# A change to a kernel

A Trainium2 kernel in raw Bass. Each change is traced through the code before it is run; then its result is given, and at the end why.

## The inputs

From the reference program:

~~~python
D_MODEL = 1024
BATCH = 1
SEQ = 256
DEPTH = 2
MEM_LEN = 256
MLA_HEADS = 8
MLA_NOPE = 64
MLA_ROPE = 32
MLA_V = 64
Q_LORA = 384
KV_LORA = 256
ROPE_THETA = 10000.0
Q_BLOCK = 128
HG_HEADS = 4
HG_KDIM = 128
HG_VDIM = 128
HG_CHUNK = 64
MEM_HEADS = 4
MEM_HDIM = 128
D_FF = 2816
N_BRANCH = 3
NORM_EPS = 1e-6
MLA_QK = MLA_NOPE + MLA_ROPE
HG_K = HG_HEADS * HG_KDIM
HG_V = HG_HEADS * HG_VDIM
MEM_W = MEM_HEADS * MEM_HDIM
IN_SPLITS = (Q_LORA, KV_LORA, MLA_ROPE, HG_K, HG_K, HG_V, HG_V, MEM_W, N_BRANCH * D_MODEL)
D_IN = sum(IN_SPLITS)
HEAD_DIM = 64
NSA_HEADS = 8
NSA_GROUPS = 2
CMP_BLOCK = 32
CMP_STRIDE = 16
CMP_HIDDEN = 256
SEL_BLOCK = 64
SEL_TOPK = 8
NSA_WINDOW = 512
SWA_HEADS = 8
SWA_GROUPS = 2
SWA_WINDOW = 128
FOX_HEADS = 8
FOX_GATE_BIAS = 3.0
REL_BUCKETS = 32
REL_MAX_DIST = 128
LN_EPS = 1e-5
DN_ALPHA = (2 * DEPTH) ** 0.25
DN_BETA = (8 * DEPTH) ** -0.25
W_A = NSA_HEADS * HEAD_DIM
KV_A = NSA_GROUPS * HEAD_DIM
W_B = SWA_HEADS * HEAD_DIM
def setup_inputs(seed=0):
    out = dict(first_inputs(seed))
    for name, value in second_inputs(seed + 1).items():
        if name != "x":
            out[name + "_2"] = value
    return out
def setup_inputs(seed=0):
    import zlib
    import numpy as np
    out = dict(_drawn_inputs(seed))
    spreads = {}
    factors = {'ffn1_norm': 4.455,
     'mix_norm': 3.771,
     'q_lat_norm': 8.0,
     'kv_lat_norm': 8.0,
     'hg_out_norm': 6.675,
     'mem_norm': 8.0,
     'ffn2_norm': 4.956,
     'final_norm': 2.764,
     'cmp_pe_k_2': 8.0,
     'cmp_pe_v_2': 7.47,
     'cmp_k_w1_2': 3.446,
     'cmp_k_w2_2': 3.462,
     'swa_sinks_2': 8.0,
     'fox_b_f_2': 64.0,
     'b_gate_2': 64.0}
    for name, (base, spread) in spreads.items():
        noise = np.random.default_rng([zlib.crc32(name.encode()), seed]).standard_normal(out[name].shape)
        drawn = base * np.exp(spread * noise) if base else spread * noise
        out[name] = __import__('jax').numpy.asarray(drawn.astype(out[name].dtype))
    for name, factor in factors.items():
        out[name] = (out[name] * factor).astype(out[name].dtype)
    return out
~~~

## The kernel

This version passes the check below. Parts that the changes do not touch are left out, as marked.

~~~python
from contextlib import ExitStack, contextmanager
import numpy as np
import concourse.bass as bass
from concourse import mybir
F32 = mybir.dt.float32
F32R = mybir.dt.float32r
I32 = mybir.dt.int32
ALU = mybir.AluOpType
ACT = mybir.ActivationFunctionType
AX = mybir.AxisListType.X
ALL = slice(None)
P = 128
S = 256
TT = S // P
D = 1024
KD = D // P
# ... lines 17 to 21 left out
PIECE = 1024
R = 4
PIECES = 220
# ... lines 25 to 38 stand in the diff
class Signal:
    def __init__(self, name, sem, book, places):
        self.name, self.sem, self.book, self.places = name, sem, book, places
        self.count = [0] * len(ITERATIONS)
        self.labels = {}
    def up(self, label=None, by=1):
        r = self.places["made in"]
        self.count[r] += by
        if label is not None:
            assert (r, label) not in self.labels, (self.name, label)
            self.labels[r, label] = self.count[r]
        return self.sem, by
    def value(self, v):
        old = self.book.get(self.name)
        r, it = self.places["made in"], self.places["iteration"]
        if old is None:
            return self.sem, 1
        count = old[0]
        base = sum(n * c for n, c in zip(ITERATIONS[:r], count[:r])) + v
        if isinstance(it, int) or not count[r]:
            return self.sem, base
        return self.sem, it * count[r] + base
    def after(self, label):
        old = self.book.get(self.name)
        if old is None:
            return self.sem, 1
        return self.value(old[1][self.places["made in"], label])
# ... lines 66 to 81 left out
        sem = self.ctx.enter_context(self.nc.semaphore("s_" + name.replace(" ", "_")))
# ... lines 83 to 99 left out
def emit(nc, a, book):
# ... lines 101 to 103 left out
    mem_dram = nc.dram_tensor("memory_transposed", (P, KD * S), F32).ap()
    with ExitStack() as ctx:
        sig = Signals(nc, ctx, book, places)
        def sb(name, shape, dt=F32):
            return ctx.enter_context(nc.sbuf_tensor(name, shape, dt))
# ... lines 109 to 120 left out
        xT = (sb("xT_upper", [P, KD, S], F32R), sb("xT_rest", [P, KD, S], F32R))
        G = sb("G", [P, 24, S])
# ... lines 123 to 125 left out
        OT = sb("OT", [P, 3, 4, S])
        par = sb("par", [P, NP_COLS])
# ... lines 128 to 130 left out
        st = sb("st", [P, 148])
        ident, CM, ones = cst[:, 0:128], cst[:, 128:384], cst[:, 384:640]
        invf, sgn, half = cst[:, 640:641], cst[:, 641:642], cst[:, 642:650]
        cmask, flip = cst[:, 680:710], cst[:, 712:840]
# ... lines 135 to 141 stand in the diff
        used = [0]
# ... lines 143 to 154 left out
        QM = take(4, S)
        KM = take(4, S)
        QH, KH, GC = (OT[:, i, :, :] for i in range(3))
# ... lines 158 to 160 left out
        VH = take(TT, 512)
        VX = take(TT, 512)
        GH = take(TT, 512)
        cT = take(5, S)
# ... lines 165 to 186 left out
        VT = take(TT, 416)
        VF = take(TT, 512)
        CB = take(TT, 8, 15)
        CF = take(2, S)
# ... lines 191 to 193 left out
        ZB = scf[:, 512:992].rearrange("p (a b) -> p a b", a=16)
        HC = scf[:, 992:1052].rearrange("p (a b) -> p a b", a=2)
# ... lines 196 to 203 left out
        def fill(eng, bank, label):
            bank_of[places["made in"], label] = bank
            sem, v = sig[bank + " read"].value(sig[bank + " full"].count[places["made in"]])
            if not (isinstance(v, int) and v <= 0):
                eng.wait_ge(sem, v)
            return BANK[bank]
        def full(label):
            return sig[bank_of[places["made in"], label] + " full"].after(label)
        def filled(label):
            return sig[bank_of[places["made in"], label] + " full"].up(label)
        def at(label):
            return BANK[bank_of[places["made in"], label]]
        def read(label):
            return sig[bank_of[places["made in"], label] + " read"].up(label)
        def taken(label):
            bank, old = bank_of[places["made in"], label], book.get(bank_of[places["made in"], label] + " full")
            return sig[bank + " read"].value(old[1][places["made in"], label] if old else 1)
# ... lines 221 to 236 left out
        def emptied(h):
            r = h % R
            return sig[f"place {r} emptied"].sem, number() * PASSES + (h // R + 1)
        def gates(place):
# ... lines 241 to 248 stand in the diff
            if h < R:
# ... lines 250 to 260 left out
        def _(pe):
            state = {"piece": 0, "free": [], "A": 0}
            def mm(out, lhsT, rhs, start, stop, up=None):
                i = pe.matmul(out, lhsT, rhs, start=start, stop=stop)
                if up is not None:
                    i.then_inc(*up)
                elif state["free"]:
                    h = state["free"].pop(0)
                    i.then_inc(*(sig["parts used"].up(h) if width(h) else (sig[f"place {h % R} emptied"].sem, 1)))
            def product(out, lhsT, rhs, start, stop, up=None):
                which = [(0, 0)] if len(lhsT) == 1 else [(0, 0), (0, 1), (1, 0)]
                for n, (a_, b_) in enumerate(which):
                    last = n == len(which) - 1
                    mm(out, lhsT[a_], rhs[b_], start and n == 0, stop and last, up if last else None)
            def piece():
                h = state["piece"]
                state["piece"] += 1
                if width(h):
                    pe.wait_ge(*emptied(h))
                    return upper[:, h % R, :], rest[:, h % R, :]
                pe.wait_ge(*loaded(h))
                return (ring[:, h % R, :],)
            def free():
                state["free"].append(state["piece"] - 1)
            def cut(parts, *index):
                return tuple(p[index] for p in parts)
            def shaped(parts, n, pattern, **kw):
                return tuple(p[:, 0:n].rearrange(pattern, **kw) for p in parts)
# ... lines 289 to 291 left out
            def next_a():
                state["A"] ^= 1
                return f"A{state['A'] ^ 1}"
            def turn(bank, label, tiles, src_ready=None):
                if src_ready is not None:
                    pe.wait_ge(*src_ready)
                out = fill(pe, bank, label)
                at_col = 0
                for n, t in enumerate(tiles):
                    i = pe.transpose(out[0:t.shape[1], at_col:at_col + P], t, ident)
                    at_col += P
                i.then_inc(*filled(label))
# ... lines 304 to 312 left out
            def features(label, n_tiles, rhs, kt, w, m=P, ready=None):
                if ready is not None:
                    pe.wait_ge(*ready)
                for n in range(0, n_tiles, 2):
                    lab = (label, n // 2)
                    out = fill(pe, next_a(), lab)
                    for j in range(2):
# ... lines 320 to 339 stand in the diff
                outs = [fill(pe, banks[t], (label, t)) for t in range(TT)]
# ... lines 341 to 350 left out
            def ffn(f, xlabel):
# ... lines 352 to 356 left out
                def up(j):
                    lab = ("ab", f, j)
                    out = fill(pe, f"A{j % 2}", lab)
                    for v in range(2):
                        s = shaped(piece(), PIECE, "p (k c) -> p k c", k=KD)
                        for k in range(KD):
                            product(out[:, v * S:(v + 1) * S], cut(s, ALL, k), cut(xT, ALL, k),
                                    k == 0, k == KD - 1, filled(lab) if v == 1 and k == KD - 1 else None)
                        free()
# ... lines 366 to 377 left out
                for j in range(FT):
                    up(j)
                    if j:
# ... lines 381 to 387 stand in the diff
                    w = keys(qt) * P
# ... lines 389 to 400 left out
                def rest(n):
                    hb, qt = todo[n]
                    for kt in range(keys(qt)):
# ... lines 404 to 409 stand in the diff
                        pe.wait_ge(*taken(("pt", name, hb, qt, kt)))
                    for j in range(4):
                        for kt in range(keys(qt)):
                            mm(out[:, j * dv:(j + 1) * dv], PT[:, n % 2, kt, j, :], v(4 * hb + j, kt),
                               kt == 0, kt == keys(qt) - 1,
                               filled(lab) if j == 3 and kt == keys(qt) - 1 else None)
                scores(*todo[0])
# ... lines 417 to 423 stand in the diff
                    turn(f"T{qt}", ("ot", name, qt), [O[:, qt, j * P:(j + 1) * P] for j in range(4)], ready(qt))
# ... lines 425 to 447 left out
            with region(pe, PREP):
                pe.wait_ge(sig["consts"].sem, 16)
                turn_x(xn, ("mem",), lambda tt: sig["scaled"].after(("mem", tt)))
            with region(pe, BLOCK1):
                state["piece"] = 0
# ... lines 453 to 458 stand in the diff
                for k in range(KD):
                    s = piece()
# ... lines 461 to 468 left out
                by_features("mq", 2)
                by_features("hq", 2)
# ... lines 471 to 477 stand in the diff
                    turn("T0", ("cT", t, 0), [cn[:, t, j * P:(j + 1) * P] for j in range(3)])
                    turn("T1", ("cT", t, 1), [cn[:, t, j * P:(j + 1) * P] for j in range(3, 5)])
                for h in range(2):
                    pe.wait_ge(*taken(("cT", 1, h)))
# ... lines 482 to 489 left out
                for t in range(TT):
                    out = fill(pe, next_a(), ("uv", t))
                    for k in range(2):
# ... lines 493 to 501 stand in the diff
                for t in range(TT):
# ... lines 503 to 508 left out
                for i in range(8):
# ... lines 510 to 519 left out
                    else:
                        lab = ("level", i, 0)
                        out = fill(pe, next_a(), lab)
                        for h in range(4):
                            mm(out[:, h * P:(h + 1) * P], tl[:, h, 0:P], tl[:, h, P:S], True, True,
# ... lines 525 to 530 stand in the diff
                for t in range(TT):
# ... lines 532 to 547 left out
                    pe.wait_ge(*taken(("uv", t)))
# ... lines 549 to 564 stand in the diff
                ffn(1, ("norm", 2))
                leave_last()
            with region(pe, BETWEEN):
                pe.wait_ge(*sig["rel tables"].value(16 * 3))
# ... lines 569 to 580 left out
            with region(pe, BLOCK2):
# ... lines 582 to 598 left out
                for z in ("k", "v"):
# ... lines 600 to 617 stand in the diff
                    if z == "k":
# ... lines 619 to 654 left out
                attention("slc", 2, qa, lambda h, w: KS[:, h // 4, h % 2, 0:w],
# ... lines 656 to 672 stand in the diff
# ... lines 673 to 676 left out
        def _(sp):
            sp.dma_start(memraw, a["mem"].rearrange("(t p) d -> p t d", p=P)).then_inc(sig["mem loaded"].sem, 16)
# ... lines 679 to 693 left out
        def _(pool):
# ... lines 695 to 697 left out
            def norm_power(i):
                for tt in range(TT):
                    pool.wait_ge(*sig["variance"].after((i, tt)))
                    pool.tensor_tensor(st[:, 8 + tt:9 + tt], st[:, tt:tt + 1], half[:, 0:1], ALU.pow)\
                        .then_inc(*sig["rstd"].up((i, tt)))
# ... lines 703 to 705 left out
            def load_rows(q):
                pool.dma_start(lnr, rows_of(q)).then_inc(*sig["rows"].up(by=16))
# ... lines 708 to 719 left out
            def until(h):
                ahead(pool, state, h, split)
            with region(pool, PREP):
                p = a["pos"]
                pool.dma_start(posi, bass.AP(p.tensor, p.offset, [[0, P], [1, S]])).then_inc(sig["positions"].sem, 16)
                pool.dma_start(flatten(MASK), a["masks"]).then_inc(sig["masks"].sem, 16)
                pool.wait_ge(sig["consts"].sem, 16)
                norm_power("mem")
# ... lines 728 to 759 stand in the diff
                    pool.wait_ge(*sig[f"T{h} read"].value(0))
                pool.dma_start(scf[0:32, 0:1024], a["onehots"]).then_inc(*sig["rel tables"].up(by=16))
                pool.dma_start(relb, a["relb"]).then_inc(*sig["rel tables"].up(by=16))
                pool.dma_start(relmask, a["relmask"]).then_inc(*sig["rel tables"].up(by=16))
                for z in (KS, KW, KB, KF):
                    v = z.rearrange("p a b c -> p (a b c)")
# ... lines 766 to 772 stand in the diff
                pool.wait_ge(*sig["rel stored"].value(16))
                pool.dma_start(BR, bass.AP(rel_dram.tensor, rel_dram.offset + 1, [[1, P], [512, 16], [1, S]]))\
                    .then_inc(*sig["bias"].up(by=16))
            with region(pool, BLOCK2) as l:
                for h in range(2):
                    pool.wait_ge(*sig[f"T{h} read"].value(0))
                load_params(l + DEPTH)
                load_rows((l + DEPTH) * 3 + 1)
# ... lines 781 to 789 stand in the diff
                load_rows((l + DEPTH) * 3 + 3)
# ... lines 791 to 793 left out
        def _(dve):
# ... lines 795 to 799 left out
            tt_, ts_, stt_ = dve.tensor_tensor, dve.tensor_scalar, dve.scalar_tensor_tensor
# ... lines 801 to 810 left out
            def rests(label):
                for tt in range(TT):
                    for h in range(2):
# ... lines 814 to 816 left out
                        tt_(xT[1][v], at(lab).rearrange("p (q c) -> p q c", q=4), xT[0][v], ALU.subtract)\
# ... lines 818 to 824 stand in the diff
                        .then_inc(*sig["scaled"].up((i, tt)))
                rests(("norm", i))
# ... lines 827 to 888 left out
            def weigh(name, n, hb, qt, w, dv, sink, gate, first):
# ... lines 890 to 904 left out
                else:
# ... lines 906 to 919 stand in the diff
                weigh(name, n - 1, *todo[n - 1], width(todo[n - 1][1]), dv, sink, gate, first)
# ... lines 921 to 946 left out
            with region(dve, PREP):
# ... lines 948 to 974 left out
                for tt in range(TT):
                    for h in range(2):
                        lab = ("mem", tt, h)
                        dve.wait_ge(*full(lab))
                        dve.tensor_copy(memT[:, 4 * h:4 * h + 4, tt * P:(tt + 1) * P],
                                        at(lab).rearrange("p (q c) -> p q c", q=4)).then_inc(*read(lab))
                dve.wait_ge(sig["x loaded"].sem, 16)
# ... lines 982 to 995 stand in the diff
# ... lines 996 to 1043 left out
                for t in range(TT):
                    for h, (lo, n) in enumerate(((0, 3), (3, 2))):
                        lab = ("cT", t, h)
                        dve.wait_ge(*full(lab))
# ... lines 1048 to 1056 stand in the diff
                    tt_(QT[:, 2 * n:2 * n + 2, :], at(lab).rearrange("p (a b) -> p a b", a=2),
                        CS.unsqueeze(1).broadcast_to([P, 2, S]), ALU.mult).then_inc(*read(lab))
# ... lines 1059 to 1113 left out
                for t in range(TT):
                    lab = ("ho", t)
                    tt_(O[:, t, :].rearrange("p (h c) -> p h c", h=4), at(lab).rearrange("p (h c) -> p h c", h=4),
                        st[:, 8 + 4 * t:12 + 4 * t].unsqueeze(2).broadcast_to([P, 4, P]), ALU.mult).then_inc(*read(lab))
                    dve.wait_ge(*taken(lab))
# ... lines 1119 to 1130 stand in the diff
                hidden(1)
# ... lines 1132 to 1138 stand in the diff
                        .then_inc(*sig["x normed"].up(("final", tt)))
                dve.wait_ge(*sig["rel tables"].value(48))
# ... lines 1141 to 1258 left out
        def _(act):
# ... lines 1260 to 1285 left out
            def until(h):
                ahead(act, state, h, split)
# ... lines 1288 to 1303 left out
            def copy(lab, out, n=None, func=ACT.Copy, piece=None, **kw):
# ... lines 1305 to 1309 left out
                    src = src[0:out.shape[0], 0:out.shape[1] * out.shape[2]].rearrange("p (a b) -> p a b", a=out.shape[1])
# ... lines 1311 to 1320 stand in the diff
                    if n == 0:
                        act.wait_ge(*sig["half gate bias"].after(0))
                    act.wait_ge(*full(lab))
                    for j in range(2):
# ... lines 1325 to 1331 stand in the diff
                    if sink:
                        act.wait_ge(*sig["sink shifted"].after((name, hb, qt)))
# ... lines 1334 to 1336 left out
                    sc = Sc[:, n % 2, :, 0:kts * P]
# ... lines 1338 to 1346 stand in the diff
            with region(act, PREP):
                act.wait_ge(sig["mem loaded"].sem, 16)
# ... lines 1349 to 1356 left out
            with region(act, BLOCK1):
# ... lines 1358 to 1363 left out
                hidden(0)
# ... lines 1365 to 1372 stand in the diff
                    if b == 0:
                        for h in range(2):
                            act.wait_ge(*taken(("norm", 1, 1, h)))
# ... lines 1376 to 1422 stand in the diff
                uppers(("norm", 2))
# ... lines 1424 to 1430 left out
            with region(act, BLOCK2):
# ... lines 1432 to 1453 left out
                for z in ("k", "v"):
# ... lines 1455 to 1463 stand in the diff
                    go(sc, sc, ACT.Exp, sig["weights"].up(("cmp", qt)))
                gate_out(gates(("sc", 0)))
                for qt in range(TT):
                    for b in range(2):
# ... lines 1468 to 1477 stand in the diff
                uppers(("norm", 1))
# ... lines 1479 to 1482 left out
        for b in BANK:
            for r in range(len(ITERATIONS)):
                put, got = ({k[1] for k in sig[b + w].labels if k[0] == r} for w in (" full", " read"))
# ... lines 1486 to 1493 left out
def tiles(w, cols=None):
    w = w if cols is None else w[:, cols]
    return w.reshape(-1, P, w.shape[1]).transpose(1, 0, 2)
def stream(i):
    out = np.zeros((2 * DEPTH * PIECES + R, P, PIECE), np.float32)
    at = [0]
    def put(*parts):
        c = 0
        for v in parts:
            n = v[0].size
            out[at[0], :, c:c + n].reshape(v.shape, copy=False)[...] = v
            c += n
        at[0] += 1
    def by_columns(w, width=P):
        t = tiles(w)
        for c in range(0, w.shape[1], width):
            put(t[:, :, c:c + width])
    def by_rows(w, n):
        t = tiles(w)
        for k in range(0, t.shape[1], n):
            put(t[:, k:k + n])
    def ffn(w1, w2):
        t1, t2 = tiles(w1), tiles(w2)
        for j in range(FT):
            put(t1[:, :, j * P:(j + 1) * P])
            put(t1[:, :, F + j * P:F + (j + 1) * P])
            if j:
                put(t2[:, j - 1])
# ... lines 1522 to 1527 stand in the diff
            [0, *cuts[2:9]], [cuts[2], *cuts[3:]]))
# ... lines 1529 to 1540 left out
        q = np.concatenate([q, q[:, :, 80:96], q[:, :, 64:80]], 2).reshape(384, 1024)
# ... lines 1542 to 1550 stand in the diff
        by_rows(i["w_out"][l], 1)
        ffn(i["w_ffn2_in"][l], i["w_ffn2_out"][l])
        assert at[0] == (l + 1) * PIECES
    for l in range(DEPTH):
# ... lines 1555 to 1564 left out
        by_rows(np.concatenate([vs, vw, vb, ga, f], 1), 2)
# ... lines 1566 to 1578 stand in the diff
# ... lines 1579 to 1611 left out
    for qt in range(TT):
# ... lines 1613 to 1629 left out
def kernel(**inputs):
# ... lines 1631 to 1633 left out
# ... lines 1634 to 1641 stand in the diff
# ... lines 1642 to 1646 left out
~~~

## The check

Each version is built for the chip and then run in the instruction-level simulator with its race detector on. The run must end, and the outputs must be finite and agree with the reference within bounds. A version can fail by a data race, a semaphore race, a deadlock, NaN or inf, wrong values, a read of memory that it has not written, or a refusal by the build. The simulator fills memory that was never written with NaN and refuses most reads of bytes that still belong to an earlier tile. The race detector takes semaphore waits and drains, with what follows from them, as order. Queue order serves between TensorE's matmuls and transposes, except in the row-tile case below; on another engine it does not order a compute instruction's write after an earlier compute instruction's read, whatever the distance. It also counts as data races, when nothing orders them, two engines on one PSUM bank and 32-partition quadrant, reads included; two matmuls from different row tiles of one tiling mode into one bank and quadrant; and two Pool instructions in which different Q7 cores both read or both write the same 16 partitions, the cores being counted from each operand's start partition. A wait on an engine's compute instruction covers its earlier compute instructions. Most reads of SBUF or PSUM bytes last written under another tensor's name are refused, padding included.

## Change 1, to the kernel above

~~~diff
--- before.py
+++ after.py
@@ -25,14 +25,14 @@
 PASSES = PIECES // R
 FFN_PIECES = 3 * FT
 _FFN = [PIECE] * FFN_PIECES
-WIDTHS = [_FFN + [640] * 8 + [PIECE] * 26 + [0] * 14 + [PIECE] * 20 + [0] * 12 + [PIECE] * 8 + _FFN,
-          _FFN + [PIECE] * 18 + [832] * 4 + [PIECE] * 12 + [0] * 10 + [PIECE] * 24 + [0] * 12 + [PIECE] * 8 + _FFN]
+WIDTHS = [_FFN + [0] * 8 + [640] * 8 + [PIECE] * 26 + [0] * 6 + [PIECE] * 20 + [0] * 12 + [PIECE] * 8 + _FFN,
+          _FFN + [PIECE] * 18 + [832] * 4 + [PIECE] * 12 + [0, PIECE] * 8 + [PIECE] * 16 + [0] * 14 + [PIECE] * 8 + _FFN]
 AFTER_MIX = PIECES - FFN_PIECES
-FILL1 = {("level", 0): [2], ("level", 1): [3], ("level", 3): [4], ("level", 5): [5], ("level", 7): [6],
-         ("mla", 0): [7], ("mla", 1): [8], ("mla", 2): [9], ("mla", 3): [10], ("mem", 0): [11]}
-FILL2 = {("cmp out", 0): [0], ("sc", 0): [1], ("slc", 0): [2], ("slc", 1): [3], ("slc", 2): [4], ("slc", 3): [5],
-         ("win", 1): [6], ("win", 2): [7], ("win", 3): [8], ("swa", 1): [9], ("swa", 3): [10], ("fox", 1): [11]}
-assert sum(FILL1.values(), []) == list(range(2, 12)) and sum(FILL2.values(), []) == list(range(12))
+FILL1 = {("level", i): [4 + i] for i in range(8)} | {
+    ("ho", 0): [12, 13], ("mla", "start"): [14, 15, 16], ("mla", 0): [17], ("mla", 1): [18], ("mla", 2): [19],
+    ("mla", 3): [20], ("mem", "start"): [21], ("mem", 0): [22], ("mem", 1): [23]}
+FILL2 = {("sc", 0): [8, 9]} | {(("slc", "win", "swa", "fox")[n // 4], n % 4): [10 + n] for n in range(14)}
+assert sum(FILL1.values(), []) == list(range(4, 24)) and sum(FILL2.values(), []) == list(range(8, 24))
 assert PIECES % R == 0 and all(len(w) == PIECES for w in WIDTHS)
 NC_COLS = 128 + 256 + 256 + 40 + 32 + 128
 NP_COLS = 512
@@ -135,7 +135,7 @@
         lnr = G[:, 0:8, :].rearrange("p a b -> p (a b)").rearrange("p (a b) -> p a b", a=2)
         memraw = lnr
         xf = xn[:, :, :].rearrange("p a b -> p (a b)")
-        memTg = xf.rearrange("p (k t) -> p k t", k=KD)
+        memTg = OT[:, 0:2, :, :].rearrange("p a b c -> p (a b) c")
         cn = xf[:, 0:1280].rearrange("p (t n) -> p t n", t=2)
         ARENA = 15132
         arena = sb("arena", [P, ARENA])
@@ -241,8 +241,8 @@
             return (FILL1 if places["made in"] == BLOCK1 else FILL2).get(place, [])
         def gate_piece(n):
             if places["made in"] == BLOCK2:
-                return 111 + 2 * n
-            return 97 + 2 * n if n < 2 else 115 + 2 * (n - 2)
+                return 101 + 2 * n if n < 8 else 116 + n - 8
+            return 104 + n if n < 4 else 114 + n - 4
         def width(h):
             return PIECE if h >= PIECES else WIDTHS[places["made in"] == BLOCK2][h]
         def parts_free(h):
@@ -320,20 +320,28 @@
                         for k in range(kt):
                             mm(out[0:m, j * S:(j + 1) * S], w(n + j, k), rhs(k), k == 0, k == kt - 1,
                                filled(lab) if j == 1 and k == kt - 1 else None)
-            def by_features(label, banks, rhs=None, bank=None):
+            def by_features(label, banks, rhs=None):
                 rhs = xT if rhs is None else rhs
-                for n in range(banks) if isinstance(banks, int) else banks:
+                for n in range(banks):
                     lab = (label, n)
-                    out = fill(pe, bank(n) if bank else next_a(), lab)
+                    out = fill(pe, next_a(), lab)
                     for j in range(2):
                         s = shaped(piece(), PIECE, "p (k c) -> p k c", k=KD)
                         for k in range(KD):
                             product(out[:, j * S:(j + 1) * S], cut(s, ALL, k), cut(rhs, ALL, k), k == 0, k == KD - 1,
                                     filled(lab) if j == 1 and k == KD - 1 else None)
                         free()
-            def gate(banks):
-                by_features("gate", banks, bank=lambda n: f"Y{2 + n % 2}")
-                assert not banks or state["piece"] == gate_piece(banks[-1]) + 1
+            def gate(pieces):
+                for n in pieces:
+                    lab, j = ("gate", n // 2), n % 2
+                    if j == 0:
+                        state["gate bank"] = fill(pe, f"Y{2 + n // 2 % 2}", lab)
+                    assert state["piece"] == gate_piece(n)
+                    s = shaped(piece(), PIECE, "p (k c) -> p k c", k=KD)
+                    for k in range(KD):
+                        product(state["gate bank"][:, j * S:(j + 1) * S], cut(s, ALL, k), cut(xT, ALL, k),
+                                k == 0, k == KD - 1, filled(lab) if j == 1 and k == KD - 1 else None)
+                    free()
             def by_tokens(label, width, lhs=None, also=None):
                 lhs = xT if lhs is None else lhs
                 banks = [next_a(), next_a()]
@@ -381,7 +389,7 @@
                         down(j - 1)
                 down(FT - 1)
                 state["A"] = 0
-            def attention(name, hbs, q, k, v, dv, causal, extra=None):
+            def attention(name, hbs, q, k, v, dv, causal, extra=None, between=None):
                 todo = [(hb, qt) for hb in range(hbs) for qt in range(TT)]
                 keys = lambda qt: TT if (qt or not causal) else 1
                 def scores(hb, qt):
@@ -404,6 +412,7 @@
                         turn(f"T{kt}", ("pt", name, hb, qt, kt),
                              [Sc[:, n % 2, j, kt * P:(kt + 1) * P] for j in range(4)],
                              sig["weights"].after((name, hb, qt)))
+                    gate(gates((name, n)))
                     lab = ("o", name, hb, qt)
                     out = fill(pe, f"Y{n % 2}", lab)
                     for kt in range(keys(qt)):
@@ -417,7 +426,10 @@
                 for n in range(len(todo)):
                     if n + 1 < len(todo):
                         scores(*todo[n + 1])
-                    gate(gates((name, n)))
+                    if n == 0:
+                        gate(gates((name, "start")))
+                        if between is not None:
+                            between()
                     rest(n)
             def turn_o(name, ready):
                 for qt in range(TT):
@@ -453,6 +465,9 @@
                 assert not state["free"]
                 turn_x(xn, ("norm", 0), lambda tt: sig["scaled"].after((0, tt)))
                 ffn(0, ("norm", 0))
+                pe.wait_ge(*sig["memory scaled"].after(0))
+                by_features("mk", 2, rhs=(memTg,))
+                by_tokens("mv", 512, lhs=(memTg,))
                 turn_x(xn, ("norm", 1), lambda tt: sig["scaled"].after((1, tt)))
                 wait_xT(("norm", 1))
                 outs = [fill(pe, f"Y{b}", ("c", b)) for b in range(4)]
@@ -471,7 +486,7 @@
                 by_features("hf", 2)
                 by_tokens("hi", 512)
                 by_tokens("hgate", 512)
-                gate([0, 1])
+                gate(range(4))
                 for t in range(TT):
                     pe.wait_ge(*taken(("c", t)))
                     pe.wait_ge(*taken(("c", 2 + t)))
@@ -493,9 +508,6 @@
                         mm(out, cT[:, 3 + k, t * P:(t + 1) * P], s[:, k, :], k == 0, k == 1,
                            filled(("uv", t)) if k == 1 else None)
                 free()
-                pe.wait_ge(*sig["memory scaled"].after(0))
-                by_features("mk", 2, rhs=(memTg,))
-                by_tokens("mv", 512, lhs=(memTg,))
                 pe.wait_ge(*sig["recurrence keys"].after(0))
                 for i in range(2):
                     pe.wait_ge(*taken(("hq", i)))
@@ -525,6 +537,7 @@
                                filled(lab) if h == 3 else None)
                 if state["A"]:
                     state["A"] = 0
+                gate(gates(("ho", 0)))
                 pe.wait_ge(*taken(("level", 7, 0)))
                 for t in range(TT):
                     pe.wait_ge(*taken(("hi", t)))
@@ -549,16 +562,17 @@
                 pe.wait_ge(*sig["rotary keys"].after(0))
                 attention("mla", 2, lambda h, qt: QT[:, h, qt * P:(qt + 1) * P], lambda h, w: KT[:, h, 0:w],
                           lambda h, kt: VM[:, kt, h * 64:(h + 1) * 64], 64, True)
-                turn_o("mla", lambda qt: taken(("o", "mla", 1, qt)))
-                for t in range(TT):
-                    turn(f"T{t}", ("ot", "hg", t), [GH[:, t, j * P:(j + 1) * P] for j in range(4)],
-                         sig["recurrence out"].after(t))
+                def turn_both():
+                    turn_o("mla", lambda qt: taken(("o", "mla", 1, qt)))
+                    for t in range(TT):
+                        turn(f"T{t}", ("ot", "hg", t), [GH[:, t, j * P:(j + 1) * P] for j in range(4)],
+                             sig["recurrence out"].after(t))
                 for n in range(2):
                     pe.wait_ge(*taken(("mq", n)))
                     pe.wait_ge(*taken(("mk", n)))
                     pe.wait_ge(*taken(("mv", n)))
                 attention("mem", 1, lambda h, qt: QM[:, h, qt * P:(qt + 1) * P], lambda h, w: KM[:, h, 0:w],
-                          lambda h, kt: VX[:, kt, h * P:(h + 1) * P], P, False)
+                          lambda h, kt: VX[:, kt, h * P:(h + 1) * P], P, False, between=turn_both)
                 turn_o("mem", lambda qt: taken(("o", "mem", 0, qt)))
                 merge()
                 turn_x(xn, ("norm", 2), lambda tt: sig["scaled"].after((2, tt)))
@@ -600,18 +614,13 @@
                     pe.wait_ge(*sig["blocks"].after(z))
                     for m in range(2):
                         out = fill(pe, next_a(), ("cmp", z, m))
-                        for lp in range(16):
-                            if lp % 8 == 0:
-                                s, = shaped(piece(), PIECE, "p (l c) -> p l c", l=8)
-                            mm(out[:, 0:30], s[:, lp % 8, :], ZB[:, lp, :], lp == 0, lp == 15,
-                               filled(("cmp", z, m)) if lp == 15 else None)
-                            if lp % 8 == 7:
-                                free()
-                    if z == "v":
-                        for _ in range(2):
-                            piece()
+                        for q in range(2):
+                            s, = shaped(piece(), PIECE, "p (l c) -> p l c", l=8)
+                            for lp in range(8):
+                                mm(out[:, 0:30], s[:, lp, :], ZB[:, 8 * q + lp, :], q == 0 and lp == 0, q == 1 and lp == 7,
+                                   filled(("cmp", z, m)) if q == 1 and lp == 7 else None)
                             free()
-                        gate(gates(("cmp out", 0)))
+                            gate([4 * (z == "v") + 2 * m + q])
                     for m in range(2):
                         pe.wait_ge(*taken(("cmp", z, m)))
                     out = fill(pe, "Y1", ("cmp out", z))
@@ -656,17 +665,20 @@
                           lambda h, kt: VT[:, kt, (h // 4) * 64:(h // 4 + 1) * 64], 64, True)
                 attention("win", 2, qa, lambda h, w: KW[:, h // 4, h % 2, 0:w],
                           lambda h, kt: VT[:, kt, 128 + (h // 4) * 64:128 + (h // 4 + 1) * 64], 64, True)
-                turn_o("nsa", lambda qt: taken(("o", "win", 1, qt)))
                 attention("swa", 2, lambda h, qt: QB[:, h // 2, qt * P:(qt + 1) * P],
                           lambda h, w: KB[:, h // 4, h % 2, 0:w],
-                          lambda h, kt: VT[:, kt, 256 + (h // 4) * 64:256 + (h // 4 + 1) * 64], 64, True)
-                turn_o("swa", lambda qt: taken(("o", "swa", 1, qt)))
+                          lambda h, kt: VT[:, kt, 256 + (h // 4) * 64:256 + (h // 4 + 1) * 64], 64, True,
+                          between=lambda: turn_o("nsa", lambda qt: taken(("o", "win", 1, qt))))
                 pe.wait_ge(*sig["decay sums"].after(0))
                 attention("fox", 2, lambda h, qt: QF[:, h // 2, qt * P:(qt + 1) * P],
                           lambda h, w: KF[:, h // 2, h % 2, 0:w],
                           lambda h, kt: VF[:, kt, h * 64:(h + 1) * 64], 64, True,
                           extra=lambda h, qt, w: ((CF[:, 0, qt * P:(qt + 1) * P], ident[:, h:h + 1].broadcast_to([P, w])),
-                                                  (ident[:, h:h + 1].broadcast_to([P, P]), CF[:, 1, 0:w])))
+                                                  (ident[:, h:h + 1].broadcast_to([P, P]), CF[:, 1, 0:w])),
+                          between=lambda: turn_o("swa", lambda qt: taken(("o", "swa", 1, qt))))
+                for _ in range(2):
+                    piece()
+                    free()
                 turn_o("fox", lambda qt: taken(("o", "fox", 1, qt)))
                 merge()
                 turn_x(x, ("norm", 1), lambda tt: sig["x normed"].after((1, tt)))
@@ -728,32 +740,33 @@
                 for h in range(2):
                     pool.wait_ge(*taken(("mem", 1, h)))
                 pool.dma_start(mem_dram, flatten(memT)).then_inc(*sig["memory stored"].up(by=16))
+                load_rows(0)
                 until(0)
             with region(pool, BLOCK1) as l:
                 for h in range(2):
                     pool.wait_ge(*sig[f"T{h} read"].value(0))
-                load_rows(l * 3 + 1)
                 load_params(l)
+                pool.wait_ge(sig["memory stored"].sem, 16)
+                pool.dma_start(OT[:, 0:2, :, :].rearrange("p a b c -> p (a b c)"), mem_dram)\
+                    .then_inc(*sig["memory back"].up(by=16))
                 state["split"] = R
                 norm_power(0)
                 pool.wait_ge(*sig["scaled"].after((0, 1)))
-                load_rows(l * 3 + 2)
+                load_rows(l * 3 + 1)
                 until(FFN_PIECES - 1)
                 norm_power(1)
-                until(FFN_PIECES + 7)
+                pool.wait_ge(*sig["scaled"].after((1, 1)))
+                load_rows(l * 3 + 2)
+                until(FFN_PIECES + 15)
                 power("latent", 4)
-                until(gate_piece(1))
-                for h in range(2):
-                    pool.wait_ge(*full(("cT", 1, h)))
-                pool.tensor_tensor(st[:, 126:127], half[:, 0:1], half[:, 0:1], ALU.subtract)
-                pool.wait_ge(*sig["memory stored"].value(0))
-                pool.dma_start(xf, mem_dram).then_inc(*sig["memory back"].up(by=16))
-                until(gate_piece(max(sum((FILL1.get(("level", i), []) for i in range(8)), []))))
+                until(gate_piece(FILL1["ho", 0][-1]))
                 power("recurrence", 8)
+                until(AFTER_MIX - 8)
+                pool.wait_ge(*sig["merged"].after("all"))
                 until(AFTER_MIX - 2)
-                pool.wait_ge(*sig["merged"].after("all"))
+                norm_power(2)
+                pool.wait_ge(*sig["scaled"].after((2, 1)))
                 load_rows(l * 3 + 3)
-                norm_power(2)
                 until(PIECES)
             with region(pool, BETWEEN):
                 for h in range(2):
@@ -766,7 +779,6 @@
                     pool.memset(v, 0.0).then_inc(*sig["cleared"].up())
                 for z in (KC, CF):
                     pool.memset(z.rearrange("p a b -> p (a b)"), 0.0).then_inc(*sig["cleared"].up())
-                load_rows(0)
                 norm_power("final")
                 pool.wait_ge(*sig["rel summed"].after(0))
                 pool.dma_start(rel_dram, relsum).then_inc(*sig["rel stored"].up(by=16))
@@ -781,9 +793,10 @@
                 state["split"] = R
                 until(FFN_PIECES - 1)
                 norm_power(0)
-                until(AFTER_MIX - 2)
+                until(AFTER_MIX - 8)
                 pool.wait_ge(*sig["merged"].after("all"))
                 load_rows((l + DEPTH) * 3 + 2)
+                until(AFTER_MIX - 2)
                 norm_power(1)
                 for h in range(2):
                     pool.wait_ge(*taken(("norm", 1, 1, h)))
@@ -818,7 +831,7 @@
                             .then_inc(*read(lab))
             def rms(i):
                 norm_variance(i)
-                dve.wait_ge(*sig["rows"].value(16 * (i + 1)))
+                dve.wait_ge(*sig["rows"].value(16 * i))
                 for tt in range(TT):
                     dve.wait_ge(*sig["rstd"].after((i, tt)))
                     stt_(xn[:, tt, :], x[:, tt, :], st[:, 8 + tt:9 + tt], lnr[:, 0, :], ALU.mult, ALU.mult)\
@@ -906,14 +919,18 @@
                     tmp = sil[:, 0, :].rearrange("p (j c) -> p j c", j=4)
                     link(tt_(tmp, src, rb, ALU.mult))
                     tt_(o, o, tmp, ALU.add).then_inc(*read(lab))
-            def attention(name, hbs, dv, causal, scale, bias, before, sink=None, gate=None, first=True):
+            def attention(name, hbs, dv, causal, scale, bias, before, sink=None, gate=None, first=True,
+                          between=None):
                 todo = [(hb, qt) for hb in range(hbs) for qt in range(TT)]
                 width = lambda qt: S if (qt or not causal) else P
-                if before is not None:
-                    for t in range(TT):
-                        dve.wait_ge(*full(("ot", before, t)))
                 for n, (hb, qt) in enumerate(todo):
                     soften(name, n, hb, qt, width(qt), scale, bias, sink)
+                    if n == 1:
+                        if before is not None:
+                            for t in range(TT):
+                                dve.wait_ge(*full(("ot", before, t)))
+                        if between is not None:
+                            between()
                     if n:
                         weigh(name, n - 1, *todo[n - 1], width(todo[n - 1][1]), dv, sink, gate, first)
                 n = len(todo)
@@ -982,14 +999,17 @@
                 dve.wait_ge(sig["masks"].sem, 16)
                 link(dve.memset(st[:, 125:126], 0.0))
             with region(dve, BLOCK1):
+                rms(0)
                 dve.wait_ge(*sig["params"].value(16))
-                rms(0)
                 b2 = par[:, 38:46]
                 m, e, s4, lb, oml = lbt[:, 0:4], lbt[:, 4:12], lbt[:, 12:16], lbt[:, 16:20], lbt[:, 20:24]
                 lg, zero = lbt[:, 24:32], lbt[:, 32:40]
                 link(tt_(m, b2[:, 0:4], b2[:, 4:8], ALU.max))
                 link(tt_(e[:, 0:4], b2[:, 0:4], m, ALU.subtract))
                 tt_(e[:, 4:8], b2[:, 4:8], m, ALU.subtract).then_inc(*sig["bounds"].up(0))
+                dve.wait_ge(*sig["memory back"].value(16))
+                tt_(memTg, memTg, par[:, 24:32].unsqueeze(2).broadcast_to([P, KD, S]), ALU.mult)\
+                    .then_inc(*sig["memory scaled"].up(0))
                 hidden(0)
                 dve.wait_ge(*sig["bounds made"].after(0))
                 link(tt_(s4, e[:, 0:4], e[:, 4:8], ALU.add))
@@ -1048,9 +1068,6 @@
                         tt_(cT[:, lo:lo + n, t * P:(t + 1) * P], at(lab)[:, 0:n * P].rearrange("p (q c) -> p q c", q=n),
                             par[:, 32 + lo:32 + lo + n].unsqueeze(2).broadcast_to([P, n, P]), ALU.mult)\
                             .then_inc(*read(lab))
-                dve.wait_ge(*sig["memory back"].value(16))
-                tt_(memTg, memTg, par[:, 24:32].unsqueeze(2).broadcast_to([P, KD, S]), ALU.mult)\
-                    .then_inc(*sig["memory scaled"].up(0))
                 for n in range(4):
                     lab = (("uq", n), 0)
                     dve.wait_ge(*full(lab))
@@ -1119,12 +1136,13 @@
                     dve.wait_ge(*taken(("hgate", t)))
                     tt_(GH[:, t, :], O[:, t, :], GH[:, t, :], ALU.mult).then_inc(*sig["recurrence out"].up(t))
                 attention("mla", 2, 64, True, 96.0 ** -0.5, causal_bias, None)
-                for t in range(TT):
-                    lab = ("ot", "hg", t)
-                    dve.wait_ge(*full(lab))
-                    ts_(OT[:, 1, :, t * P:(t + 1) * P], at(lab).rearrange("p (q c) -> p q c", q=4), par[:, 37:38], None,
-                        ALU.mult).then_inc(*read(lab))
-                attention("mem", 1, P, False, 128.0 ** -0.5, None, "mla")
+                def recurrence_turned():
+                    for t in range(TT):
+                        lab = ("ot", "hg", t)
+                        dve.wait_ge(*full(lab))
+                        ts_(OT[:, 1, :, t * P:(t + 1) * P], at(lab).rearrange("p (q c) -> p q c", q=4), par[:, 37:38],
+                            None, ALU.mult).then_inc(*read(lab))
+                attention("mem", 1, P, False, 128.0 ** -0.5, None, "mla", between=recurrence_turned)
                 merge(mergedA)
                 add_sums("mix")
                 rms(2)
@@ -1132,7 +1150,7 @@
                 add_sums(1)
             with region(dve, BETWEEN):
                 norm_variance("final")
-                dve.wait_ge(*sig["rows"].value(16))
+                dve.wait_ge(*sig["rows"].value(0))
                 for tt in range(TT):
                     dve.wait_ge(*sig["rstd"].after(("final", tt)))
                     stt_(x[:, tt, :], x[:, tt, :], st[:, 8 + tt:9 + tt], lnr[:, 0, :], ALU.mult, ALU.mult)\
@@ -1311,10 +1329,13 @@
                 else:
                     src = src[0:out.shape[0], 0:out.shape[1]]
                 go(out, src, func, read(lab), **kw)
-            def gate_out(banks):
-                for n in banks:
+            def gate_out(pieces):
+                for n in pieces:
+                    until(gate_piece(n))
+                    if n % 2 == 0:
+                        continue
+                    n = n // 2
                     lab = ("gate", n)
-                    until(gate_piece(n))
                     if places["made in"] == BLOCK1:
                         copy(lab, G[:, 2 * n:2 * n + 2, :], func=ACT.Tanh, scale=0.5)
                         continue
@@ -1325,7 +1346,8 @@
                         i = 2 * n + j
                         go(G[:, i, :], at(lab)[:, j * S:(j + 1) * S], ACT.Tanh, read(lab) if j else step(),
                            bias=st[:, 96 + i:97 + i], scale=0.5)
-            def attention(name, hbs, causal, sink=False):
+            def attention(name, hbs, causal, sink=False, between=None):
+                gate_out(gates((name, "start")))
                 todo = [(hb, qt) for hb in range(hbs) for qt in range(TT)]
                 for n, (hb, qt) in enumerate(todo):
                     kts = TT if (qt or not causal) else 1
@@ -1338,9 +1360,11 @@
                     if sink:
                         linked()
                     go(sc, sc, ACT.Exp, sig["weights"].up((name, hb, qt)))
-                    gate_out(gates((name, n)))
+                    if n == 0 and between is not None:
+                        between()
                     for kt in range(kts):
                         copy(("pt", name, hb, qt, kt), PT[:, n % 2, kt, :, :])
+                    gate_out(gates((name, n)))
             def turned(name, br):
                 for qt in range(TT):
                     copy(("ot", name, qt), OT[:, br, :, qt * P:(qt + 1) * P])
@@ -1365,8 +1389,12 @@
                 act.wait_ge(*sig["bounds"].after(1))
                 go(lb_g, lb_g, ACT.Ln, sig["bounds made"].up(1))
                 squares(1, x, after=("y", 0))
+                for n in range(2):
+                    copy(("mk", n), KM[:, 2 * n:2 * n + 2, :], piece=67 + 2 * n)
+                for t in range(TT):
+                    copy(("mv", t), VX[:, t, :], piece=73)
                 uppers(("norm", 1))
-                until(FFN_PIECES + 7)
+                until(FFN_PIECES + 15)
                 for b in range(4):
                     act.wait_ge(*full(("c", b)))
                     t, lo, hi = b % 2, (0, 384)[b // 2], (384, 640)[b // 2]
@@ -1376,47 +1404,44 @@
                     act.activation(cn[:, t, lo:hi], at(("c", b))[:, 0:hi - lo], ACT.Square,
                                    accum_out=st[:, 16 + b:17 + b]).then_inc(*sig["latent squares"].up(b))
                 for n in range(2):
-                    copy(("mq", n), QM[:, 2 * n:2 * n + 2, :], piece=77 + 2 * n)
+                    copy(("mq", n), QM[:, 2 * n:2 * n + 2, :], piece=85 + 2 * n)
                 for n in range(2):
-                    copy(("hq", n), QH[:, 2 * n:2 * n + 2, :], func=ACT.Silu, piece=81 + 2 * n)
+                    copy(("hq", n), QH[:, 2 * n:2 * n + 2, :], func=ACT.Silu, piece=FFN_PIECES + 23 + 2 * n)
                 for n in range(2):
                     lab = ("hf", n)
-                    until(85 + 2 * n)
+                    until(93 + 2 * n)
                     act.wait_ge(*full(lab))
                     v = at(lab).rearrange("p (a b) -> p a b", a=2)
                     go(KH[:, 2 * n:2 * n + 2, :], v, ACT.Sigmoid, step(), scale=-1.0)
                     go(EB[0][:, 2 * n:2 * n + 2, :], v, ACT.Abs, sig["forget read"].up(n))
                 for t in range(TT):
-                    copy(("hi", t), VH[:, t, :], piece=91)
-                for t in range(TT):
-                    copy(("hgate", t), GH[:, t, :], func=ACT.Silu, piece=95)
+                    copy(("hi", t), VH[:, t, :], piece=FFN_PIECES + 33)
+                for t in range(TT):
+                    copy(("hgate", t), GH[:, t, :], func=ACT.Silu, piece=103)
                 act.wait_ge(*sig["forget read"].after(1))
                 go(EB[0], EB[0], ACT.Exp, step(), scale=-1.0)
                 linked()
                 go(EB[0], EB[0], ACT.Ln, sig["forget log"].up(0), bias=1.0)
+                gate_out([0, 1])
                 act.wait_ge(*sig["forget gap"].after(0))
                 go(EB[1], EB[1], ACT.Exp, step())
                 linked()
                 go(EB[1], EB[1], ACT.Ln, sig["forget log"].up(1), bias=1.0)
-                gate_out([0, 1])
+                gate_out([2, 3])
                 for n in range(4):
                     copy(("uk", n), KT[0:64, 2 * n:2 * n + 2, :])
                 for t in range(TT):
                     copy(("uv", t), VM[:, t, :])
-                for n in range(2):
-                    copy(("mk", n), KM[:, 2 * n:2 * n + 2, :])
-                for t in range(TT):
-                    copy(("mv", t), VX[:, t, :])
                 for i in range(8):
                     act.wait_ge(*sig["gaps"].after((i, 1)))
                     go(EB[i % 2], EB[i % 2], ACT.Exp, sig["decays"].up(i))
                     gate_out(gates(("level", i)))
+                gate_out(gates(("ho", 0)))
                 for t in range(TT):
                     act.wait_ge(*full(("ho", t)))
                     go(O[:, t, :], at(("ho", t)), ACT.Square, sig["out squares"].up(t))
                 attention("mla", 2, True)
-                turned("mla", 0)
-                attention("mem", 1, False)
+                attention("mem", 1, False, between=lambda: turned("mla", 0))
                 turned("mem", 2)
                 until(AFTER_MIX - 2)
                 squares(2, x, after=("y", "mix"))
@@ -1455,9 +1480,9 @@
                     if z == "v":
                         act.wait_ge(*full(("cmp out", "k")))
                     for m in range(2):
-                        copy(("cmp", z, m), HC[:, m, :], func=ACT.Gelu_apprx_tanh,
-                             piece=101 + 4 * (z == "v") + 2 * m)
-                gate_out(gates(("cmp out", 0)))
+                        n = 4 * (z == "v") + 2 * m
+                        copy(("cmp", z, m), HC[:, m, :], func=ACT.Gelu_apprx_tanh, piece=gate_piece(n + 1) - 1)
+                        gate_out([n, n + 1])
                 for qt in range(TT):
                     act.wait_ge(*sig["shifted"].after(("cmp", qt)))
                     sc = scf[:, qt * 1024:qt * 1024 + 120]
@@ -1468,10 +1493,8 @@
                         copy(("ptc", qt, b), PT[0:15, qt, b, :, :])
                 attention("slc", 2, True)
                 attention("win", 2, True)
-                turned("nsa", 0)
-                attention("swa", 2, True, sink=True)
-                turned("swa", 1)
-                attention("fox", 2, True)
+                attention("swa", 2, True, sink=True, between=lambda: turned("nsa", 0))
+                attention("fox", 2, True, between=lambda: turned("swa", 1))
                 turned("fox", 2)
                 until(AFTER_MIX - 2)
                 squares(1, x, st[:, 26:28])
@@ -1522,6 +1545,9 @@
         put(t2[:, FT - 1])
     for l in range(DEPTH):
         ffn(i["w_ffn1_in"][l], i["w_ffn1_out"][l])
+        kv = i["w_mem_kv"][l]
+        by_columns(kv[:, :512])
+        by_rows(kv[:, 512:], 2)
         w = i["w_in"][l]
         cuts = np.cumsum([0, 384, 256, 32, 512, 512, 512, 512, 512, 3072])
         lat, kr, hq, hf, hi, hg, mq, gate = (w[:, p:q] for p, q in zip(
@@ -1542,9 +1568,6 @@
         by_columns(q, 256)
         put(tiles(i["w_uk"][l]))
         put(tiles(i["w_uv"][l]))
-        kv = i["w_mem_kv"][l]
-        by_columns(kv[:, :512])
-        by_rows(kv[:, 512:], 2)
         by_columns(gate[:, 4 * P:])
         for n in ("w_o_mla", "w_o_hg", "w_o_mem"):
             by_columns(i[n][l], 256)
@@ -1566,13 +1589,16 @@
         by_columns(qc)
         by_columns(kx)
         by_rows(vx, 2)
+        gate, g = tiles(i["w_gate_2"][l]), 0
         for n in ("cmp_k_w1_2", "cmp_v_w1_2"):
             t = tiles(i[n][l])
             for c in range(0, 256, P):
                 for k in range(0, 16, 8):
                     put(t[:, k:k + 8, c:c + P])
+                    put(gate[:, :, g:g + P])
+                    g += P
+        by_columns(i["w_gate_2"][l][:, g:])
         at[0] += 2
-        by_columns(i["w_gate_2"][l])
         for n in ("w_br_a_2", "w_br_b_2", "w_br_c_2"):
             by_columns(i[n][l], 256)
         by_rows(i["w_out_2"][l], 1)
@@ -1634,8 +1660,9 @@
     arrays = {
         "x": i["x"].reshape(S, D), "mem": i["mem"].reshape(S, D), "pos": i["positions"].reshape(1, S),
         "weights": stream(i), "params": params(i),
-        "rows": np.concatenate([np.stack([i["final_norm"], i["final_norm"]])[None]] + [
+        "rows": np.concatenate([
             np.stack([i[n][l], i[n][l]])[None] for l in range(DEPTH) for n in ("ffn1_norm", "mix_norm", "ffn2_norm")] + [
+            np.stack([i["final_norm"], i["final_norm"]])[None]] + [
             np.stack([i[f"ln{n}_{p}_2"][l] for p in "gb"])[None] for l in range(DEPTH) for n in (1, 2, 3)]),
         "relb": i["rel_bias_2"], **constants(),
     }
~~~

### Trace

Step 1. The hunks, in order.
- WIDTHS and FILL tables: ring piece widths, and gates counted in 24 single pieces.
- `memTg`: moves from `xf` (xn) to `OT[:, 0:2]`.
- `gate_piece`: new piece numbers.
- `by_features`, `gate`: one piece per call, bank Y2 or Y3, opened at even n.
- PE attention: the gate moves inside `rest`, and a `between` hook is added.
- PE BLOCK1: mk/mv move to just after ffn(0), `gate([0, 1])` becomes `gate(range(4))`, a gate goes before ho, and `turn_both` is added.
- PE BLOCK2: cmp products interleave with gates, turns move into `between`, and two spare pieces sit before the fox turn.
- Pool: `load_rows` and the memory DMA move, and the norm powers and merged wait shift.
- DVE: `rows` thresholds, the memory scaling moved, `between`.
- ACT: gate_out per piece, mk/mv copies moved, piece numbers.
- Host: stream order, and `rows` with final_norm moved to index 6.

Step 2. Widths. 22 FFN tiles give FFN_PIECES = 66. BLOCK1: 66+8+8+26+6+20+12+8+66 = 220. BLOCK2: 66+18+4+12+16+16+14+8+66 = 220. Both asserts on the lengths hold. FILL1 lists 4..11, 12, 13, 14..16, 17..20, 21, 22, 23, which is 4..23. FILL2 lists 8, 9, 10..23. Both match their asserts.

Step 3. Do the piece numbers in BLOCK1 agree with the stream? mk takes 66..69 and mv 70..73, all width 0, so `(ring[...],)` pairs with `(memTg,)`. The latent pieces are 74..81 at width 640. The mq copies name 85 and 87, hq 89 and 91, hf 93 and 95, hi 99, hgate 103. Gates 0..3 are 104..107, the six width-0 pieces are 108..113 (uq, uk, uv), and gates 4..23 are 114..133. `104 + n if n < 4 else 114 + n - 4` gives exactly that, and the host puts kv after ffn. The count agrees.

Step 4. BLOCK2 pieces. cmp takes 100, 102, ..., 114 and gates take 101, 103, ..., 115, matching `101 + 2 * n`. The host writes one cmp piece and one gate piece in turn. Gates 8..23 are 116..131. Pieces 132 and 133 are the two skipped by `at[0] += 2` and consumed by the added `piece()`/`free()` pair. The merge's first two matmuls pop those frees. Pieces 134 and 135 use places 2 and 3, so the merge can start before places 0 and 1 are released.

Step 5. Can ACT stall PE in the cmp loop? ACT's copy for (k,0) calls `until` with piece `gate_piece(1) - 1` = 102, which covers gate piece 101. Then `gate_out([0, 1])` calls `until` with 101 and 103. For (v,0) it first waits for `full(("cmp out", "k"))`; PE reaches that after gate 3 (piece 107), which ACT has already prepared. No cycle shows there. Where DVE raises "half gate bias" is left out.

Step 6. Banks. Gate pair n//2 uses Y2 or Y3, and attention outputs use Y0 or Y1. Pair 8 opens at mla start (piece 16) and closes at mla 0 (17); between them come scores on banks not printed, and T turns. The bank of "ho" is left out. No collision is visible in the printed lines.

Step 7. memTg in OT. Pool waits for the T reads and "memory stored", then loads OT[:, 0:2]. DVE waits `sig["memory back"].value(16)`, scales in place and raises "memory scaled", on which PE waits before mk. QH and KH share those bytes, but ACT writes them only after `full` of hq and hf, which PE fills after mk and mv. A wait on a PE instruction covers the earlier ones. This place is ordered.

Step 8. Row indices. The host order is now rows 0..5 for the six rms norms and 6 for final_norm. PREP loads row 0. In BLOCK1 iteration l the loads are l*3+1, l*3+2 and l*3+3. DVE `rms(i)` waits `value(16 * i)`, which on the PREP base of 16 gives 16, 32, 48 for l=0, and 48 more for l=1. At the end of l=1, row 6 is in place and BETWEEN waits for `value(0)`. The counts agree with the loads.

Step 9. When does each load write, and who else uses those bytes? `lnr = G[:, 0:8, :]` is unchanged context, so each `pool.dma_start(lnr, rows_of(q))` writes G slices 0..7.
- Load l*3+1 follows `scaled (0,1)`; no gate is live in G at that time.
- Load l*3+2 now follows `pool.wait_ge(*sig["scaled"].after((1, 1)))`, before `until(FFN_PIECES + 15)`. It used to follow `merged after("all")`, in the form of l*3+3.

After rms(1) the mix begins, and ACT runs `copy(lab, G[:, 2 * n:2 * n + 2, :], func=ACT.Tanh, scale=0.5)` for pairs 0, 1, 2, 3. Those are G[:, 0:2], [2:4], [4:6], [6:8], exactly the bytes of lnr.

Step 10. Is the DMA ordered with the tanh writes? The load raises only "rows" by 16, and the printed waiter for that increment is `rms(2)` on DVE, with total 48 for l=0, after the merge. ACT's gate_out([0, 1]) waits for `full(("gate", 0))` from PE. PE's gate pieces depend on the Pool splits of 104 and 105, but those are Pool instructions issued after the DMA was started. Issue is not completion: per the Trainium skill's page on DMA, the ordering an author has is the full completion semaphore. Nothing in the chain to ACT carries that count. So the DMA write of G[:, 0:8] and the ACT writes of G[:, 0:2] onwards are unordered.

Step 11. Does the later wait help? `pool.wait_ge(*sig["merged"].after("all"))` remains after `until(AFTER_MIX - 8)`, but no row load follows it until l*3+3, after scaled (2,1). BLOCK2 keeps its load directly behind that wait. In BLOCK1 the wait guards nothing it needs to. Even if the DMA landed early, the tanh gates would replace the norm weights in lnr, and `rms(2)` would multiply by `lnr[:, 0, :]` filled with gate values. That would be finite but wrong on every schedule.

Step 12. Remaining places. The PREP load of row 0 overwrites memraw after `taken(("mem", 1, h))`, and memraw has been consumed by then. The load l*3+3 follows `scaled (2,1)` and comes after the merge. The two transposes in `turn_both` keep their waits, and DVE and ACT both read them in `between`.

Step 13. Weighing. The early row load into G conflicts with the gate writes in the first BLOCK1 iteration. The detector counts the unordered pair whatever the timing, so the race should be reported before the wrong values reach the comparison. The forecast is a data race on G, with wrong results behind it.

Verdict before the run: it fails with a data race (chance of passing: 3 in 100).

### Result

The version failed with a data race.

~~~text
RaceCondition: Single-core race (core 0)
WRITE(G) without proper synchronization with prior op WRITE(G) that updates s_rows to 48, but this WRITE only waited on s_rows >= 32. The prior op is SDMA packets on SWDGE queue 0 (qPoolDynamic) engines 0,1,2,3,4,5,6,7,8,9,10,11,12,13,14,15 (#7 on engine 0).
Prior Instruction I-15837 :  PL DMACopy out=[dt.float32@G_set:[[6144, 128], [1, 2048]], R64[Pool_bcreg0_lo:Pool_bcreg0_hi]] in=[dt.float32@in_rows_set:R[Pool_tmp_15835][[0, 128], [1, 2048]], R64[Pool_bcreg0_lo:Pool_bcreg0_hi]] queue=qPoolDynamic mode=Copy oob_is_err=True cce_op=AluOpType.bypass single_packet=False ant_dge_precooked=False  update:S[s_rows]+=16
Current Instruction I-26267 : ACT Activation wait:S[s_Y2_full]>=R[Activation_tmp_26264] out=[dt.float32@G_set:[[6144, 128], [1, 512]]] in=[dt.float32@psY_set+1024:[[2048, 128], [1, 512]], 0, 0.5, 0] func=ActivationFunctionType.Tanh  update:S[s_Y2_read]++1
~~~

## Trying a fix

Step 10 found it: I-15837 is Pool's `load_rows(l * 3 + 2)` into G, raising `s_rows` to 48; I-26267 is ACT's first gate Tanh, covered only to 32. Moving the load behind `merged` orders it after the gates, as in BLOCK2, and before `rms(2)`.

~~~diff
--- before.py
+++ after.py
@@ -757,5 +757,4 @@
                 norm_power(1)
                 pool.wait_ge(*sig["scaled"].after((1, 1)))
-                load_rows(l * 3 + 2)
                 until(FFN_PIECES + 15)
                 power("latent", 4)
@@ -764,4 +763,5 @@
                 until(AFTER_MIX - 8)
                 pool.wait_ge(*sig["merged"].after("all"))
+                load_rows(l * 3 + 2)
                 until(AFTER_MIX - 2)
                 norm_power(2)
~~~

The load now starts after the merge has finished with the gates, so neither the Tanh writes nor the gate values can meet the norm weights. The order and number of row loads stay the same, so `rms(2)` still waits for 48 in the first iteration. The left-out merge likely raises "all" after its last use of G. A second fault hidden later in the large change is the main risk. Chance of passing: 86 in 100.

The patched version passed the check.

The pass confirms the moved load and turns up no further fault; the patched version was not run on a chip. It cures the fault: the norm weights reach `lnr` only after the merge. It gives up only the early row load. The wait on `sig["scaled"].after((1, 1))` stays with no load directly behind it, so it adds order that this fault does not need. The forecast's remark on when the merge raises "all" guesses at left-out lines.

## Why change 1 failed

The deciding rule is in the code and the message: a write that is to follow a DMA's write of the same bytes must be ordered after that DMA's completion, and by the Trainium skill's page on DMA its semaphore shows only at the full count that the data has landed. A DMA that is to follow another write must instead be started after that write, as in the patch. Before the change, the load of these same norm weights, then row `l * 3 + 3`, stood behind `pool.wait_ge(*sig["merged"].after("all"))`. A chip would be harmed: a late DMA overwrites gates, and an early one leaves `rms(2)` tanh values as weights.

The trace in hindsight. The forecast of the trace was right, and by the right cause: steps 9 and 10 decided it, and step 8's thresholds of 16, 32 and 48 recount correctly.

Step 12 is false in "The two transposes in `turn_both`": it makes four `turn` calls, two for mla and two for hg, of four tiles each. Step 1 is false in "one piece per call": `gate` loops over the pieces it is given, as in `gate(range(4))`, and `by_features` still takes two pieces per bank. Step 6 is false in "between them come scores": `attention` issues the scores of `todo[0]` and `todo[1]` before `gate(gates((name, "start")))`, so only the T turns of `rest(0)` lie between gates 16 and 17.

Step 10's dependence of PE on the Pool splits, and the unprinted banks of step 6, rest on left-out lines. The patched version passes with the piece numbers, `memTg` in `OT`, the cmp interleaving and the two skipped pieces unchanged, which settles the doubts of steps 5 and 6 for the simulator. Step 11's wrong values behind the race were not run, and its "on every schedule" goes too far: a DMA that lands after the tanh writes leaves `rms(2)` the true weights and overwrites the gates instead, and one that lands after the last read of the gates would give right values.

To carry over. When a load into an aliased buffer is moved earlier, list every read and write of the underlying bytes between its new place and its reader. Check that each is ordered, directly or through other waits, either before the load starts or after its full semaphore count. A write ordered after the load but before its reader still destroys the data.
